# A change to a kernel

A Trainium2 kernel in raw Bass. Each change is traced through the code before it is run; then its result is given, and at the end why.

## The inputs

From the reference program:

~~~python
D_MODEL = 2048
BATCH = 1
SEQ = 256
DEPTH = 2
N_EVEN = (DEPTH + 1) // 2
N_ODD = DEPTH // 2
N_MEM = 256
ROPE_THETA = 500000.0
ROT_FRAC = 4
EPS = 1e-6
Q_BLOCK = 128
MLA_HEADS = 8
MLA_Q_RANK = 512
MLA_KV_RANK = 256
MLA_NOPE = 128
MLA_ROPE = 64
MLA_V = 128
MOBA_HEADS = 8
MOBA_DH = 128
MOBA_BLOCK = 256
MOBA_TOPK = 3
MOBA_QCHUNK = 32
SWA_HEADS = 16
SWA_KV_HEADS = 2
SWA_DH = 64
SWA_WINDOW = 128
DIL_HEADS = 6
DIL_DH = 128
DIL_PATTERNS = ((128, 1), (512, 4), (2048, 16))
MEM_HEADS = 4
MEM_DH = 128
MEMQ_W = MEM_HEADS * MEM_DH
EVEN_VW = MLA_HEADS * MLA_V + MOBA_HEADS * MOBA_DH + MEMQ_W
EVEN_SPLITS = (MLA_Q_RANK, MLA_KV_RANK, MLA_ROPE, 3 * MOBA_HEADS * MOBA_DH, MEMQ_W, EVEN_VW)
EVEN_IN = sum(EVEN_SPLITS)
ODD_VW = SWA_HEADS * SWA_DH + DIL_HEADS * DIL_DH + MEMQ_W
ODD_SPLITS = ((SWA_HEADS + 2 * SWA_KV_HEADS) * SWA_DH, 3 * DIL_HEADS * DIL_DH, MEMQ_W, ODD_VW)
ODD_IN = sum(ODD_SPLITS)
GRID_W = 64
CTX_LEN = 256
N_MIXERS = 2
N_LRU = (DEPTH + 1) // 2
def setup_inputs(seed=0):
    out = dict(first_inputs(seed))
    for name, value in second_inputs(seed + 1).items():
        if name != "x":
            out[name + "_2"] = value
    return out
def setup_inputs(seed=0):
    import zlib
    import numpy as np
    out = dict(_drawn_inputs(seed))
    spreads = {}
    factors = {'ev_norm_g': 8.0,
     'ev_q_norm_g': 8.0,
     'ev_kv_norm_g': 8.0,
     'ev_mem_norm_g': 8.0,
     'od_norm_g': 8.0,
     'od_sinks': 33.362,
     'od_mem_norm_g': 8.0,
     'final_norm_g': 2.807,
     'lru_conv_b_2': 3.117,
     'lru_gate_b_2': 25.695,
     'att_q_norm_2': 8.0,
     'att_k_norm_2': 8.0,
     'att_lambda_2': 6.981,
     'att_subln_2': 4.822}
    for name, (base, spread) in spreads.items():
        noise = np.random.default_rng([zlib.crc32(name.encode()), seed]).standard_normal(out[name].shape)
        drawn = base * np.exp(spread * noise) if base else spread * noise
        out[name] = __import__('jax').numpy.asarray(drawn.astype(out[name].dtype))
    for name, factor in factors.items():
        out[name] = (out[name] * factor).astype(out[name].dtype)
    return out
~~~

## The kernel

This version passes the check below. Parts that the changes do not touch are left out, as marked.

~~~python
import math
from contextlib import ExitStack
import numpy as np
import concourse.bass as bass
from concourse import mybir
F32 = mybir.dt.float32
F32R = mybir.dt.float32r
ACT = mybir.ActivationFunctionType
ALU = mybir.AluOpType
AX = mybir.AxisListType.X
P = 128
SEQ = 256
D = 2048
KT = D // P
TT = SEQ // P
EPS = 1e-6
NEG = -1e30
MLA_HEADS, MLA_QR, MLA_KVR, NOPE, ROPE, MLA_DV = 8, 512, 256, 128, 64, 128
# ... lines 19 to 22 left out
EV_CKV = MLA_QR
EV_KPE = EV_CKV + MLA_KVR
EV_LAT = EV_KPE + ROPE
# ... lines 26 to 40 left out
OD_IN = OD_GATE + OD_VW
EV_QA = EV_QKV
EV_KVA = EV_QA + MLA_HEADS * (NOPE + ROPE)
ATT_HEADS, ATT_DH = 16, 64
GROUPS = 4
LRU_C = 8.0
LAM_INIT = 0.8 - 0.6 * math.exp(-0.3 * 1)
CHUNK = 512
SLOTS = 8
HIS = 4
UNIT = 2 * CHUNK
CONSTS = {}
MASKW = P + SEQ
def _lay_consts():
    at = 0
# ... lines 56 to 62 left out
def shape_constants():
    out = np.zeros((P, NCONST), np.float32)
    def put(name, a):
        at, width = CONSTS[name]
# ... lines 67 to 108 left out
    def __init__(self, name, kind, q, k, v, gate, y0, mask, scale, mem=None, sink=None):
        self.name, self.kind, self.q, self.k, self.v, self.gate, self.y0 = name, kind, q, k, v, gate, y0
        self.mask, self.scale, self.mem, self.sink = mask, scale, mem, sink
# ... lines 112 to 114 left out
    def s_at(self, tt, kt=0):
# ... lines 116 to 140 left out
    after = {}
# ... lines 142 to 149 left out
def lay_turns(first, plan, units, mod_gaps):
    turns, at = [], 0
# ... lines 152 to 199 left out
POS = {unit: at for at, unit in enumerate(RING)}
assert len(POS) == len(RING)
UNIT0 = {stage: POS[stage, 0] for stage in ("od_out", "lru_in", "lru_out", "att_in", "att_out")}
LO_BY = []
SPLIT_BEFORE = []
# ... lines 205 to 263 left out
    return ("ev_b", 4 + i // 2) if h is MOBA else ("od_b", 6 if h is DIL else 2)
ROPES = ("kpe", "moba0", "moba1", "mla", "swa0", "swa1", "dil")
def roped(name):
    return ROPES.index(name) + 1
YT = [("ev", p, 4 + j % 4) for j, p in enumerate((8, 9, 4, 5, 6, 7))] + [("ev", p, 6 + p % 2) for p in range(4)] \
# ... lines 269 to 275 stand in the diff
        def sb(name, shape, dtype=F32, owner=ctx):
            return owner.enter_context(nc.sbuf_tensor(name, shape, dtype))
        def sem(name):
            return ctx.enter_context(nc.semaphore(name))
        PS = ctx.enter_context(nc.psum_tensor("ps", [P, 8, CHUNK], F32))
        X = sb("x_res", [P, TT, D])
# ... lines 282 to 287 left out
        ST = sb("stats", [P, 9, 4])
        HS = sb("head_stats", [P, 2, 16])
        SC = sb("scalars", [P, 512])
# ... lines 291 to 306 left out
        BUF = sb("second_block", [P, 17536])
        FTH = sb("features_hi", [P, KT, 2 * SEQ], F32R)
        FTL = sb("features_lo", [P, KT, 2 * SEQ], F32R)
        def raw(U, n=UNIT):
            return RA[:, U % SLOTS, 0:n]
        def high(U, n=UNIT):
            return WH[:, SPLIT_BEFORE[U] % HIS, 0:n]
        def low(U, n=UNIT):
            return WL[:, U % SLOTS, 0:n]
        def const(name):
            at, width = CONSTS[name]
# ... lines 318 to 322 left out
        def at(v, i=None, per=0):
            return v if i is None else i * per + v
# ... lines 325 to 333 left out
        HE = HB[:, 0:TT * EV_W].rearrange("p (t c) -> p t c", c=EV_W)
        HO = HB[:, 0:TT * OD_IN].rearrange("p (t c) -> p t c", c=OD_IN)
        MEMX = MEMB[:].rearrange("p (t d) -> p t d", t=TT)
        GR = GRB[:].rearrange("p (v c) -> p v c", c=P)
        HQ = AR[:, 0:TT * EV_LAT].rearrange("p (t c) -> p t c", c=EV_LAT)
# ... lines 339 to 347 left out
        S = a_s.rearrange("p (a c) -> p a c", a=2)
# ... lines 349 to 351 left out
        NM, LS, RL, ES, SN = (HS[:, :, j:j + 2] for j in (0, 2, 4, 6, 8))
        XN, CN, CX = (BUF[:, j * TT * D:(j + 1) * TT * D].rearrange("p (t d) -> p t d", t=TT) for j in range(3))
        FG = BUF[:, 12288:12288 + D]
        TMP_B = BUF[:, 14336:16384].rearrange("p (j c) -> p j c", j=4)
        YL = BUF[:, 0:KT * 2 * SEQ].rearrange("p (k s) -> p k s", s=2 * SEQ)
        l_xc, l_gw, l_ri, SG, l_hs, LAF, LWF = carve(BUF, 8192, (1024, 1024, 2048, 512, 1024, 1024, 1024))
        XC = l_xc.rearrange("p (b c s) -> p b c s", b=2, c=2)
        GW = l_gw.rearrange("p (b j d) -> p b j d", b=2, j=4)
        RI = l_ri.rearrange("p (j s) -> p j s", j=4)
        HSC = l_hs.rearrange("p (d s) -> p d s", d=2)
        LTMP = l_hs
        LA = LAF.rearrange("p (d s) -> p d s", d=2)
        LW = LWF.rearrange("p (d s) -> p d s", d=2)
        LTAB = SC[:, 164:164 + 18 * 12].rearrange("p (k j) -> p k j", j=12)
# ... lines 366 to 372 stand in the diff
        def DIAG(j):
            first = (16384 if j < 8 else D) + (j % 2) * 512
            return BUF[:, first:first + 512].rearrange("p (k d) -> p k d", k=4)
        d_qk, d_v, d_g, d_y, d_qkt, d_e, d_pt, d_os = carve(BUF, 0, (3072, 2048, 1024, 4096, 3072, 2048, 1024, 1024))
# ... lines 377 to 384 left out
        DSQ = BUF[:, 13312:16384]
        DT1, DT2 = d_qkt[:, 0:512], d_qkt[:, 512:1024]
        DS48, DS8 = SC[:, 0:48], SC[:, 48:56]
        DYH, DYL = FTH[:, :, 0:SEQ], FTL[:, :, 0:SEQ]
        s_const, s_consta, s_rows, s_mem, s_x, s_bc, s_ctx, s_fg, s_cx2, s_out = map(sem, (
            "const_loaded", "first_const_loaded", "vector_rows_loaded", "mem_loaded", "x_loaded", "bcast_loaded",
            "ctx_loaded", "final_g_loaded", "ctx_loaded_again", "out_stored"))
        s_w = [sem(f"weights_landed{j}") for j in range(SLOTS)]
        s_hi, s_lo, s_lop, s_wused = map(sem, ("weights_hi", "weights_lo_by_vector", "weights_lo_by_gpsimd", "weight_units_used"))
        s_vt, s_vec, s_cond, s_cs = map(sem, ("vectors_transposed", "vectors_ready", "cond_hi", "cond_ready"))
        s_sq, s_sqc, s_ms, s_rt, s_rs = map(sem, ("squares_summed", "chunk_squares_summed", "mean_square", "root_taken", "rstd_ready"))
        s_xn, s_xt, s_tmp, s_xh, s_xl = map(sem, ("rows_normalized", "rows_transposed", "features_scaled", "features_hi", "features_lo"))
        s_gd, s_ge, s_rh, s_re = map(sem, ("chunk_first_tile_done", "chunk_evicted", "residual_gated", "residual_added"))
        s_rope, s_kpe, s_kpt = map(sem, ("rope_done", "kpe_transposed", "kpe_ready"))
        s_kd, s_kdt, s_kts, s_t1, s_qk, s_sc, s_sm, s_mx, s_ex, s_pt, s_pe, s_o, s_rl, s_ys, s_yt, s_yh, s_ye = map(sem, (
            "swa_keys_doubled", "swa_keys_transposed", "swa_keys_ready", "head_qk_transposed", "head_qk_ready", "head_scores",
            "head_masked", "head_max", "head_exp", "head_p_transposed", "head_p_ready", "head_out", "head_recip", "head_y",
            "y_pair_transposed", "y_pair_hi", "y_pair_lo"))
# ... lines 403 to 410 stand in the diff
            "lru_ix", "lru_b", "lru_scan", "lru_sum", "lru_y", "lru_block_vectors"))
        s_yhi, s_ylo = map(sem, ("y_hi", "y_lo"))
        s_dg, s_gb, s_gbe = map(sem, ("gate_diag", "gate_bcast", "gate_bcast_ready"))
        s_dqe, s_dstep, s_tstep, s_pstep, s_dm, s_dp0, s_qn = map(sem, (
            "diff_chunk_evicted", "diff_head_step", "diff_tail_step", "diff_prep_step", "diff_qk_ms", "diff_qk_root", "diff_qk_normal"))
        s_e1, s_e2, s_e3, s_e4, s_e5, s_e8, s_e9, s_e10, s_e11, s_oe = map(sem, (
            "diff_qk_transposed", "diff_qk_ready", "diff_scores", "diff_max", "diff_exp", "diff_weights",
            "diff_w_transposed", "diff_w_ready", "diff_o", "diff_o_ready"))
        s_om, s_or, s_oy, s_dyt, s_dye = map(sem, ("diff_o_ms", "diff_o_root", "diff_y", "diff_y_transposed", "diff_y_ready"))
# ... lines 420 to 427 left out
        def landed(U, i=None, per=0):
            return at(16 * (U // SLOTS + 1), i, 16 * per // SLOTS)
        def lo_made(U, i=None, per=0, turns=0):
            pool, before = LO_BY[U]
            return s_lop if pool else s_lo, at(before + 1 - turns * per, i, per)
        def raw_free(U, i=None, per=0, turns=0):
            return s_wused, at(U + 1 - turns * per, i, per)
        @block.sync
        def _(sp):
# ... lines 437 to 447 left out
            def unit(U, w, k0, nk, col, n, i=None, per=0):
                dst = raw(U, nk * n).rearrange("p (k n) -> p k n", k=nk)
                cols = col if i is None else sp.snap(col)
# ... lines 451 to 473 left out
            for U, (stage, u) in enumerate(RING[:FIRST_LOOPED]):
                weights(U, stage, u)
                if U == 3:
                    sp.dma_start(X[:], t["x"].rearrange("b (t p) d -> p (b t) d", p=P)).then_inc(s_x, 16)
# ... lines 478 to 480 left out
            def lru_units(i):
                loop = i is not None
                for b in range(2):
                    n = sp.snap(i * 2 + b) if loop else b
                    for part in range(2):
                        for half in range(2):
                            U = UNIT0["lru_in"] + b * 4 + part * 2 + half
                            unit(U, lw, half * 8, 8, i * 256 + (part * D + b * P) if loop else part * D + b * P, P, i, 8 if loop else 0)
                    if loop:
                        sp.wait_ge(s_gt, i * 2 + b - 1)
                    else:
                        sp.wait_ge(s_xn, 1)
                    for d in range(2):
                        for g in range(2):
                            sp.dma_start(GW[:, b, d * 2 + g, :], gwv[:, d, g, bass.ds(n, 1), :]).then_inc(s_gw[b], 16)
# ... lines 496 to 513 left out
            for c in range(4):
                sp.wait_ge(s_re, RES0["att_out"] + c + 1)
                sp.dma_start(ov[:, :, c * CHUNK:(c + 1) * CHUNK], X[:, :, c * CHUNK:(c + 1) * CHUNK]).then_inc(s_out, 16)
            sp.wait_ge(s_out, 64)
        @block.tensor
        def _(pe):
            def split_ready(U, i=None, per=0):
                pe.wait_ge(*lo_made(U, i, per))
            def multiply(U, k0, nk, kt, n, tiles, x, i=None, per=0, hold=None, order=None, tile_done=None):
# ... lines 523 to 534 left out
                mm.then_inc(s_wused, 1)
# ... lines 536 to 539 left out
            def xt(k, m):
                cols = slice(k * SEQ + m * P, k * SEQ + (m + 1) * P)
# ... lines 542 to 557 left out
            fills = [0]
            def to_features(rows, first=0, count=8, before=None):
                for j in range(first, first + count):
                    q = fills[0]
                    if q >= 4:
                        pe.wait_ge(s_tmp, q - 3)
                    if before is not None:
                        before(j)
                    for k in range(2):
                        for tt in range(TT):
                            col = (k * TT + tt) * P
                            mm = pe.transpose(PS[:, 4 + q % 4, col:col + P], rows(tt, 2 * j + k), ident)
                    mm.then_inc(s_xt, 1)
                    fills[0] += 1
            def tiles_of(rows):
                return lambda tt, k: rows[:, tt, k * P:(k + 1) * P]
            def features_ready(ahead=0):
                pe.wait_ge(s_xl, fills[0] - ahead)
            MB = 3
            def fill_mod(u):
                m, j = divmod(u, 8)
                U = POS["mod", u]
# ... lines 580 to 697 left out
            def mem1(k, m):
                cols = slice(k * SEQ + m * P, k * SEQ + (m + 1) * P)
# ... lines 700 to 723 left out
            pe.wait_ge(s_tmp, FEATURES_LAT + 3)
# ... lines 725 to 770 left out
            def x_added(c):
                return lambda j: pe.wait_ge(s_re, RES0["ev_out"] + c + 1)
# ... lines 773 to 777 left out
            def x_ready(u):
                pe.wait_ge(s_xl, FEATURES_OD + u + 1)
# ... lines 780 to 785 left out
            pe.wait_ge(s_re, RES0["ev_out"] + 4)
# ... lines 787 to 796 left out
            def od_out(u):
                c, j = divmod(u, 9)
                hold = None
                if u == 0:
                    hold = {1: (s_ge, evicted("od_c", 0))}
                elif j == 0:
                    hold = {m: (s_re, RES0["od_out"] + c - 1) for m in range(TT)} if c >= 2 else {0: (s_ye, len(YT)), 1: (s_modd, N_MOD)}
                multiply(POS["od_out", u], 2 * j, 2, 18, CHUNK, [(m, 2 * (c % 2) + m) for m in range(TT)], xt, hold=hold)
            for p in range(9):
                pe.wait_ge(s_ye, YT_AT["od", p] + 1)
                od_out(p)
                for q in (range(3, 5), range(5, 7), range(7, 9))[p] if p < 3 else ():
                    if q == 3:
                        pe.wait_ge(s_ge, evicted("od_c", 0))
                    if q >= 7:
                        pe.wait_ge(s_ys, 2 * (q + 15))
# ... lines 813 to 850 stand in the diff
                pe.wait_ge(s_dg, j + 1)
                for k in range(4):
                    mm = pe.matmul(PS[:, bank, k * P:(k + 1) * P], ONES, DIAG(j)[:, k, :], start=True, stop=True)
                mm.then_inc(s_gb, 1)
            def ft(k, m):
                return FTH[:, k, m * P:(m + 1) * P], FTL[:, k, m * P:(m + 1) * P]
# ... lines 857 to 861 left out
            pe.wait_ge(s_sg, KT + 1)
            product("lru_out", 0, KT, CHUNK, all_tiles(0), lru_y)
            pe.wait_ge(s_gs, KT + 2)
# ... lines 865 to 867 left out
            product("lru_out", 1, KT, CHUNK, all_tiles(1), ft)
            for c in range(2, 4):
                pe.wait_ge(s_re, RES0["lru_out"] + c - 1)
                product("lru_out", c, KT, CHUNK, all_tiles(c), ft)
            pe.wait_ge(s_re, RES0["att_out"])
# ... lines 873 to 875 left out
            def att_unit(i, u):
                part, v = divmod(u, 8)
# ... lines 878 to 952 left out
            pe.wait_ge(s_xn, 3)
            to_features(tiles_of(XN), 0, 4)
            lat = fills[0] - 4
            for u in range(8):
                if u < 4:
                    to_features(tiles_of(XN), 4 + u, 1)
                if u == 0:
                    pe.wait_ge(s_re, RES0["att_out"])
                pe.wait_ge(s_xl, lat + u + 1)
                att_unit(-1, u)
                if u == 4:
                    pe.wait_ge(s_xn, 4)
# ... lines 965 to 987 left out
            last = GROUPS - 1
# ... lines 989 to 1009 left out
        def _(act):
# ... lines 1011 to 1020 left out
            def his(stage, units, n=UNIT, i=None, per=0):
                for u in units:
                    hi(UNIT0[stage] + u, n, i, per)
            made = [0]
            def hi_to(end):
                for s in range(made[0], end):
                    U = SPLIT_UNITS[s]
                    hi(U, unit_width(*RING[U]))
                made[0] = max(made[0], end)
            def squares(r, rows, junk):
                for j, row in enumerate(rows):
                    if SQUARED[r] - len(rows) + j:
                        act.wait_ge(s_sq, SQUARED[r] - len(rows) + j)
                    act.activation(junk[:, 0:row.shape[-1]], row, ACT.Square, accum_out=ST[:, r, j:j + 1]).then_inc(s_sq, 1)
            sums = [0]
            def chunk_squares(tiles, sums_of, c, junk):
                for tt in range(TT):
                    if sums[0]:
                        act.wait_ge(s_sqc, sums[0])
                    act.activation(junk, tiles[:, tt, c * CHUNK:(c + 1) * CHUNK], ACT.Square, accum_out=sums_of[:, tt, c:c + 1]).then_inc(s_sqc, 1)
                    sums[0] += 1
            def root(r, n):
                act.wait_ge(s_ms, r + 1)
                act.activation(ST[:, r, 0:n], ST[:, r, 0:n], ACT.Sqrt).then_inc(s_rt, 1)
            fills = [0]
            def scale_features(scale, shift, tmp, first=0, count=8):
                for j in range(first, first + count):
                    q = fills[0]
                    fills[0] += 1
                    act.wait_ge(s_xt, q + 1)
                    if q >= 4:
                        act.wait_ge(s_xl, q - 3)
                    for k in range(2):
                        ins = act.activation(tmp[:, q % 4, k * SEQ:(k + 1) * SEQ], PS[:, 4 + q % 4, k * SEQ:(k + 1) * SEQ], ACT.Identity,
                                             scale=scale(2 * j + k), bias=0.0 if shift is None else shift(2 * j + k))
                    ins.then_inc(s_tmp, 1)
            def evict(stage, c):
                act.wait_ge(s_gd, EVICTED.index((stage, c)) + 1)
                r, j0, n, silu = {"mkv0": 0, "mkv1": 0, "ev_a": 1, "ev_b": 1, "uq": 2, "ukv": 2, "od_b": 3, "od_c": 3}[stage], 0, CHUNK, False
                cols = slice(c * CHUNK, (c + 1) * CHUNK)
                if stage in ("mkv0", "mkv1"):
                    rows = MKV[:, 0 if stage == "mkv0" else 1]
                elif stage == "ev_a":
                    rows, cols, n = HQ, slice(EV_CKV, EV_LAT) if c else slice(0, MLA_QR), EV_LAT - EV_CKV if c else MLA_QR
                elif stage == "ev_b":
                    rows, silu = HE, c >= EV_GATE // CHUNK
                elif stage == "uq":
                    rows, cols = HE, slice(EV_QA + c * CHUNK, EV_QA + (c + 1) * CHUNK)
                elif stage == "ukv":
                    rows, j0, cols = HE, 2, slice(EV_KVA + c * CHUNK, EV_KVA + (c + 1) * CHUNK)
                elif stage == "od_b":
                    rows, silu = HO, c >= OD_GATE // CHUNK
                else:
                    rows, silu, n, cols = HO, True, OD_IN % CHUNK, slice(OD_IN // CHUNK * CHUNK, OD_IN)
                if stage in ("uq", "od_b"):
                    act.wait_ge(s_rs, r + 1)
                for m in range(TT):
                    if m:
                        act.wait_ge(s_wused, multiplied(stage, c))
                    act.activation(rows[:, m, cols], PS[:, BANKS[stage, c][m], 0:n], ACT.Silu if silu else ACT.Copy,
                                   scale=ST[:, r, j0 + m:j0 + m + 1]).then_inc(s_ge, 1)
            def follow(units):
                for unit in units:
                    U = POS[unit]
                    if U in LAST_OF:
                        evict(*LAST_OF[U])
                    hi_to(split_behind(U))
# ... lines 1088 to 1115 left out
            def token_tiles(rows):
                return [rows[:, tt, :] for tt in range(TT)]
# ... lines 1118 to 1131 left out
            act.wait_ge(s_lam, 1)
            act.activation(SC[:, 0:32], SC[:, 0:32], ACT.Exp, scale=-1.0)
            act.activation(SC[:, 64:66], SC[:, 64:66], ACT.Exp).then_inc(s_exl, 1)
            hi_to(12)
            scale_features(gvec("od_mem_norm_g"), None, TMP_X, 4, 4)
            act.wait_ge(s_rs, 2)
# ... lines 1138 to 1152 left out
            for j, (first, end) in enumerate(((0, MLA_QR), (0, MLA_QR), (EV_CKV, EV_KPE), (EV_CKV, EV_KPE))):
                act.wait_ge(s_sq, SQUARED[1] + j)
                act.activation(JUNK_LAT[:, 0:end - first], HQ[:, j % 2, first:end], ACT.Square, accum_out=ST[:, 2, j:j + 1]).then_inc(s_sq, 1)
# ... lines 1156 to 1181 left out
            act.wait_ge(s_re, RES0["od_out"])
# ... lines 1183 to 1192 left out
            for p in range(3, 9, 2):
                follow([("od_out", (p - 3) // 2)])
                y_hi_of("od", p)
                y_hi_of("od", p + 1)
            follow([("od_out", u) for u in range(3, 6)])
            act.dma_start(CX, t["ctx_2"].rearrange("b (t p) d -> p (b t) d", p=P)).then_inc(s_ctx, 16)
            act.dma_start(FG, t["final_norm_g"].unsqueeze(0).to_broadcast([P, D])).then_inc(s_fg, 16)
# ... lines 1200 to 1229 stand in the diff
                for k in range(first, first + count):
                    act.copy(dest[:, k, :], src[:, k, :]).then_inc(s_yhi, 1)
            def lru_block(b, ahead, i=None):
                n = lambda plus: b + plus if i is None else i * 2 + (b + plus)
                act.wait_ge(s_gt, n(1))
                act.wait_ge(s_y, n(2))
                for j in range(4):
                    act.activation(RI[:, j, :], PS[:, 4 + j, :], ACT.Sigmoid, bias=BV[:, b % 2, 5 + j:6 + j])
                act.activation(SG, PS[:, 2 + b % 2, :], ACT.Sigmoid).then_inc(s_sg, 1)
                if ahead is None:
                    y_hi(0, 4, FTH, YL)
                act.wait_ge(s_sg, n(2))
                for d in range(2):
                    act.activation(LA[:, d, :], RI[:, 2 * d, :], ACT.Exp, scale=BV[:, b % 2, 9 + d:10 + d])
# ... lines 1244 to 1249 left out
                act.activation(LWF, LWF, ACT.Sqrt, scale=-1.0).then_inc(s_sqr, 1)
# ... lines 1251 to 1263 left out
            act.wait_ge(s_y, KT + 2)
            y_hi(KT - 1, 1, FTH, YL)
            act.dma_start(CX, t["ctx_2"].rearrange("b (t p) d -> p (b t) d", p=P)).then_inc(s_cx2, 16)
# ... lines 1267 to 1270 left out
            def lru_squares(c):
                act.wait_ge(s_re, RES0["lru_out"] + c + 1)
# ... lines 1273 to 1279 left out
            act.wait_ge(s_re, RES0["lru_out"] + 4)
            chunk_squares(X, SQL, 3, BUF[:, 7680:8192])
            root(7, 2)
            act.wait_ge(s_re, RES0["lru_out"] + 5)
# ... lines 1284 to 1290 left out
            def take_chunk(i, part, dest, tiles, bank, silu=False):
                act.wait_ge(s_wused, i * 32 + (UNIT0["att_in"] + 32 + 8 * part + 8))
# ... lines 1293 to 1295 left out
            def exponentials(i, s):
                act.wait_ge(s_e4, i * 8 + (s + 1))
                for c in range(2):
                    ins = act.activation(DE[:, s % 2, c, :], PS[:, 4 + c, :], ACT.Exp, bias=NM[:, s % 2, c:c + 1],
                                         accum_out=LS[:, s % 2, c:c + 1])
# ... lines 1301 to 1304 left out
            def outputs_root(i):
                act.wait_ge(s_om, i + 1)
                act.activation(DS8, DS8, ACT.Sqrt).then_inc(s_or, 1)
# ... lines 1308 to 1317 left out
            def projections_behind(i, heads):
# ... lines 1319 to 1324 left out
                act.activation(DS48, DS48, ACT.Sqrt).then_inc(s_dp0, 1)
# ... lines 1326 to 1352 left out
            last = GROUPS - 1
# ... lines 1354 to 1375 left out
        def _(dve):
            steps = [0]
            def link(ins):
                steps[0] += 1
                ins.then_inc(s_dve, 1)
                dve.wait_ge(s_dve, steps[0])
# ... lines 1382 to 1389 left out
            def lo_to(end):
                for s in range(made[0], end):
                    U = SPLIT_UNITS[s]
                    lo(U, unit_width(*RING[U]))
                made[0] = max(made[0], end)
            def mean_square(r, widths):
                dve.wait_ge(s_sq, SQUARED[r])
                first = 0
                for n, width in widths:
                    ins = dve.tensor_scalar(ST[:, r, first:first + n], ST[:, r, first:first + n], 1.0 / width, EPS, ALU.mult, ALU.add)
                    first += n
                ins.then_inc(s_ms, 1)
            def mean_square_of_chunks(r, sums_of, summed):
                dve.wait_ge(s_sqc, summed)
                link(dve.tensor_reduce(ST[:, r, 0:TT], sums_of, AX, ALU.add))
                dve.tensor_scalar(ST[:, r, 0:TT], ST[:, r, 0:TT], 1.0 / D, EPS, ALU.mult, ALU.add).then_inc(s_ms, 1)
            def rstd(r, n):
                dve.wait_ge(s_rt, r + 1)
                dve.reciprocal(ST[:, r, 0:n], ST[:, r, 0:n]).then_inc(s_rs, 1)
            fills = [0]
            def split_features(dest_hi, dest_lo, tmp, first=0, count=8, off=0):
                for j in range(first, first + count):
                    q = fills[0]
                    fills[0] += 1
                    dve.wait_ge(s_tmp, q + 1)
                    src, h = tmp[:, q % 4, :], dest_hi(j + off)
                    if len(h.shape) == 3:
                        src = src.rearrange("p (k s) -> p k s", k=2)
                    dve.tensor_copy(h, src).then_inc(s_xh, 1)
                    dve.wait_ge(s_xh, q + 1)
                    dve.tensor_tensor(out=dest_lo(j + off), in0=src, in1=h.bitcast(F32), op=ALU.subtract).then_inc(s_xl, 1)
            def rope(name, x, table, rot, lead):
                tab = const(table).rearrange("p (t z c) -> p t z c", t=TT, z=2)
                half = rot // 2
# ... lines 1424 to 1426 left out
                def part(v, first, end):
                    return v[:, :, :, first:end] if len(lead) == 2 else v[:, :, first:end]
# ... lines 1429 to 1451 left out
            def mod_columns(m, bank=3):
# ... lines 1453 to 1455 left out
                sums = PS[:, bank, 0:8].rearrange("p (k w) -> p k w", w=2)
                dve.tensor_tensor(out=MODT[:, layer, 4 * c:4 * c + 4, :], in0=sums, in1=GT[:, first:first + 4].unsqueeze(2).to_broadcast([P, 4, 2]),
                                  op=ALU.add).then_inc(s_modd, 1)
            def ropes_behind(stage, u):
                heads = lambda H, first, end, c: (lambda tt: H[:, tt, first:end].rearrange("p (h c) -> p h c", c=c))
                if (stage, u) in (("ev_b", 8 * 4 + 7), ("ev_b", 8 * 5 + 7)):
                    half = u // 8 - 4
# ... lines 1463 to 1482 left out
            def follow(units):
                for unit in units:
                    lo_to(split_behind(POS[unit] - 1))
                    ropes_behind(*unit)
            def y_lo_of(layer, p):
                j = YT_AT[layer, p]
                cols = slice(2 * p * SEQ, (2 * p + 2) * SEQ)
                dve.wait_ge(s_yh, j + 1)
                dve.tensor_tensor(out=ATL[:, cols], in0=PS[:, YT[j][2], :], in1=ATH[:, cols].bitcast(F32), op=ALU.subtract).then_inc(s_ye, 1)
            def head_turn(turn):
# ... lines 1493 to 1531 left out
                for a in range(2):
                    dve.wait_ge(s_o, n0 + a + 1)
                    if h.pair:
                        dve.tensor_tensor(out=LS[:, a, :], in0=LS[:, a, :], in1=ES[:, a, :], op=ALU.add).then_inc(s_l2, 1)
                        dve.wait_ge(s_l2, 2 * i + h.sink + a + 1)
                    dve.reciprocal(RL[:, a, :], LS[:, a, :]).then_inc(s_rl, 1)
# ... lines 1538 to 1575 left out
            dve.tensor_reduce(SC[:, 64:66], LVP.rearrange("p (z c) -> p z c", z=2), AX, ALU.add).then_inc(s_lam, 1)
# ... lines 1577 to 1581 left out
            dve.wait_ge(s_exl, 1)
# ... lines 1583 to 1603 left out
            dve.sem_inc(s_ltab, 1)
# ... lines 1605 to 1664 left out
            for l in range(2):
                for w in range(2):
                    j = 2 * l + w
                    dve.scalar_tensor_tensor(out=MSC[:, 16 * j:16 * j + 16], in0=MODT[:, l, KT:2 * KT, w], scalar=1.0,
                                             in1=vec("norm_g_2", 16 * l, 16), op0=ALU.add, op1=ALU.mult).then_inc(s_msc, 1)
            def normalized(dest, rows, r):
                dve.wait_ge(s_rs, r + 1)
                for tt in range(TT):
                    ins = dve.tensor_scalar(dest[:, tt, :], rows[:, tt, :], ST[:, r, tt:tt + 1], None, ALU.mult)
                ins.then_inc(s_xn, 1)
            O = SPLIT_BEFORE[UNIT0["od_out"]]
            lo_to(O + 13)
            residual_add("od_out", 0)
            lo_to(O + 18)
            mean_square(4, [(2, D)])
            lo_to(O + 22)
            residual_add("od_out", 1)
            rstd(4, 2)
# ... lines 1683 to 1704 stand in the diff
                dve.wait_ge(s_bv, n(1))
                u = PS[:, b, :].rearrange("p (c s) -> p c s", c=2)
                xc = XC[:, b, :, :]
                taps = BV[:, b, :]
                dve.tensor_scalar(xc, u, taps[:, 2:3], taps[:, 4:5], ALU.mult, ALU.add).then_inc(s_cv, 1)
                for step, (j, first, end) in enumerate(((0, 2, SEQ), (1, 1, SEQ), (3, 0, SEQ - 1))):
                    dve.wait_ge(s_cv, n(0) * 3 + (step + 1))
                    ins = dve.scalar_tensor_tensor(out=xc[:, :, first:end], in0=u[:, :, first + j - 2:end + j - 2], scalar=taps[:, j:j + 1],
                                                   in1=xc[:, :, first:end], op0=ALU.mult, op1=ALU.add)
                    ins.then_inc(s_cv if step < 2 else s_xc, 1)
            def decays(n, b):
# ... lines 1716 to 1718 left out
                dve.scalar_tensor_tensor(out=LWF, in0=LTMP, scalar=1.0, in1=LWF, op0=ALU.add, op1=ALU.mult).then_inc(s_w2, 1)
                dve.tensor_tensor(out=SG, in0=PS[:, 2 + b, :], in1=SG, op=ALU.mult).then_inc(s_gs, 1)
            def recur(n):
# ... lines 1722 to 1725 left out
                scan = lambda h, first, end, step, h0: dve.tensor_tensor_scan(
                    out=HSC[:, h, first:end][:, ::step], data0=LA[:, h, first:end][:, ::step], data1=LW[:, h, first:end][:, ::step],
                    initial=h0, op0=ALU.mult, op1=ALU.add)
# ... lines 1729 to 1733 left out
                dve.tensor_tensor(out=HSC[:, 0, :], in0=HSC[:, 0, :], in1=HSC[:, 1, :], op=ALU.add).then_inc(s_hsum, 1)
                dve.wait_ge(s_hsum, n(1))
                y = YL[:, n(0), :] if isinstance(n(0), int) else YL[:, bass.ds(n(0), 1), :].squeeze(1)
                dve.tensor_tensor(out=y, in0=HSC[:, 0, :], in1=SG, op=ALU.mult).then_inc(s_y, 1)
            def y_lo(first, count, dest_hi, dest_lo, src, base):
                for k in range(first, first + count):
                    dve.wait_ge(s_yhi, base + k + 1)
                    dve.tensor_tensor(out=dest_lo[:, k, :], in0=src[:, k, :], in1=dest_hi[:, k, :].bitcast(F32),
# ... lines 1742 to 1750 stand in the diff
                    conv(block_n(b + 1, i), 1 - b)
                    recur(block_n(b, i))
            decays(block_n(KT - 2), 0)
            conv(block_n(KT - 1), 1)
            recur(block_n(KT - 2))
            los("lru_out", range(0, 4))
            y_lo(0, 4, FTH, FTL, YL, 0)
            decays(block_n(KT - 1), 1)
            recur(block_n(KT - 1))
            y_lo(4, KT - 5, FTH, FTL, YL, 0)
            los("lru_out", range(4, 6))
            y_lo(KT - 1, 1, FTH, FTL, YL, 0)
# ... lines 1763 to 1768 left out
            def gated_residual(stage, c, used, tiles, gates, bank, rows, scratch, again=0):
                cols = slice(c * CHUNK, (c + 1) * CHUNK)
                q = RES0[stage] + c + again
                dve.wait_ge(s_wused, used)
                dve.wait_ge(s_gbe, rows)
                dve.wait_ge(s_re, q)
# ... lines 1775 to 1777 left out
                dve.wait_ge(s_rh, q + 1 - RES0["lru_out"])
# ... lines 1779 to 1781 left out
                ins.then_inc(s_re, 1)
            def lru_residual(c, first=0, count=4, again=0):
                tiles = [CX[:, 0, :], CX[:, 1, :], X[:, 0, :], X[:, 1, :]][first:first + count]
                gated_residual("lru_out", c, multiplied("lru_out", c), tiles, [G_CTX, G_CTX, G_LAT, G_LAT][first:first + count],
                               4 * ((c + 1) % 2) + first, 8, BUF[:, 0:2048], again)
            for j in range(2):
                gate_diagonals(j, 0, 0)
            los("lru_out", range(6, 12))
# ... lines 1790 to 1792 left out
            lru_residual(0)
            los("lru_out", range(12, 16))
            for c in range(2, 4):
                los("lru_out", range(8 * c, 8 * c + 4))
                lru_residual(c - 1)
# ... lines 1798 to 1808 stand in the diff
            axial = const("axial").rearrange("p (t z a y f) -> p t z a y f", t=TT, z=2, a=2, y=2)
            PER_HEADS, PER_TAIL, PER_PREP = 8 * 3, 5, 12
            def linker(s, i, per):
                done = [0]
                def link(ins):
                    done[0] += 1
                    ins.then_inc(s, 1)
                    dve.wait_ge(s, i * per + done[0])
                return link, done
            def att_lo(i, units):
                for u in units:
                    lo(UNIT0["att_in"] + 32 + u if not isinstance(i, int) else UNIT0["att_in"] + 32 * (i + 1) + u, UNIT,
                       None if isinstance(i, int) else i, 32)
            def maxima(i, s):
                dve.wait_ge(s_e3, i * 8 + (s + 1))
                dve.tensor_reduce(NM[:, s % 2, :], PS[:, 4:6, :], AX, ALU.max, negate=True).then_inc(s_e4, 1)
            def combine(i, s, link):
# ... lines 1826 to 1830 left out
                dve.scalar_tensor_tensor(out=DE[:, a, 0, :], in0=DE[:, a, 0, :], scalar=RL[:, a, 0:1], in1=DE[:, a, 1, :],
                                         op0=ALU.mult, op1=ALU.add).then_inc(s_e8, 1)
# ... lines 1833 to 1837 left out
            def outputs_square(i, link):
# ... lines 1839 to 1841 left out
                dve.tensor_scalar(DS8, DS8, 1.0 / P, EPS, ALU.mult, ALU.add).then_inc(s_om, 1)
# ... lines 1843 to 1850 left out
            def qk_square(i, link):
# ... lines 1852 to 1854 left out
                dve.tensor_scalar(DS48, DS48, 1.0 / ATT_DH, EPS, ALU.mult, ALU.add).then_inc(s_dm, 1)
# ... lines 1856 to 1920 left out
            last = GROUPS - 1
# ... lines 1922 to 1957 left out
        def _(pool):
            def weights_lo(U, i=None):
                pool.wait_ge(s_hi, at(SPLIT_BEFORE[U] + 1, i, 8))
                pool.tensor_tensor(out=low(U), in0=raw(U), in1=high(U).bitcast(F32),
# ... lines 1962 to 1968 left out
                pool.tensor_copy(BV[:, b, :], LTAB[:, n, :] if isinstance(n, int) else LTAB[:, bass.ds(n, 1), :].squeeze(1)).then_inc(s_bv, 1)
            def lru_ix(b, i=None):
                pool.wait_ge(s_sg, at(b + 2, i, 2))
                for d in range(2):
# ... lines 1973 to 1978 stand in the diff
            for b in range(2):
                for u in range(4):
                    weights_lo(UNIT0["lru_in"] + 4 * b + u)
            with pool.Fori(0, KT // 2 - 1) as i:
                for b in range(2):
                    lru_ix(b, i)
                    for u in range(4):
                        weights_lo(UNIT0["lru_in"] + 4 * b + 8 + u, i)
                    pool.wait_ge(s_y, i * 2 + (b + 3))
# ... lines 1988 to 2009 left out
~~~

## The check

Each version is built for the chip and then run in the instruction-level simulator with its race detector on. The run must end, and the outputs must be finite and agree with the reference within bounds. A version can fail by a data race, a semaphore race, a deadlock, NaN or inf, wrong values, a read of memory that it has not written, or a refusal by the build. The simulator fills memory that was never written with NaN and refuses most reads of bytes that still belong to an earlier tile.

## Change 1, to the kernel above

~~~diff
--- before.py
+++ after.py
@@ -269,7 +269,8 @@
     + [("od", p, (0, 4, 5, 2, 4, 5, 2, 4, 5)[p]) for p in range(9)]
 YT_AT = {(layer, p): j for j, (layer, p, _) in enumerate(YT)}
 RES0 = {"ev_out": 0, "od_out": 4, "lru_out": 8, "att_out": 13}
-FEATURES_LAT, FEATURES_OD = 24, 27
+FEATURES_LAT, FEATURES_OD, FEATURES_CTX = 24, 27, 35
+CTX_BEHIND = {28: (4,), 30: (5,), 32: (6,), 34: (7, 2), 35: (0, 1, 3)}
 def build(nc, t, consts, out):
     ctx = ExitStack()
     with ctx:
@@ -366,7 +367,8 @@
         BV = SC[:, 380:404].rearrange("p (b j) -> p b j", b=2)
         NSINK = SC[:, 404:436].rearrange("p (h t) -> p h t", t=TT)
         NLAM = SC[:, 436:437]
-        SQX, SQL, SQC = (SC[:, j:j + 8].rearrange("p (t c) -> p t c", t=TT) for j in (72, 56, 64))
+        SQX, SQL, SQC, SQG = (SC[:, j:j + 8].rearrange("p (t c) -> p t c", t=TT) for j in (72, 56, 64, 80))
+        XG, JUNK_C = XN, BUF[:, 16384:16384 + CHUNK]
         MSC = SC[:, 440:504]
         G_LAT, G_CTX, G_ATT = BUF[:, 12288:14336], BUF[:, 14336:16384], BUF[:, 0:D]
         ONES = BUF[:, 17408:17536]
@@ -403,8 +405,9 @@
         s_sk, s_sk2, s_l2 = map(sem, ("sink_shifted", "sink_max", "sink_added"))
         s_mods, s_modt, s_modd, s_msc = map(sem, ("mod_rows_ready", "mod_summed", "mod_ready", "mod_scale_ready"))
         s_dve = sem("vector_step")
-        s_lam, s_exl, s_ltab, s_xf = map(sem, ("lru_decay_ready", "lru_exp_ready", "lru_table_ready", "x_final"))
-        SQUARED = np.cumsum([2, 2, 4, 2, 2, 0, 2]).tolist()
+        s_lam, s_exl, s_ltab, s_xg, s_xn0, s_xn1 = map(sem, (
+            "lru_decay_ready", "lru_exp_ready", "lru_table_ready", "x_times_final_g", "rows0_chunk_normalized", "rows1_chunk_normalized"))
+        SQUARED = np.cumsum([2, 2, 4, 2, 2]).tolist()
         s_gw = [sem(f"gate_weights_landed{b}") for b in range(2)]
         s_cv, s_xc, s_gt, s_sg, s_gs, s_ab, s_w2a, s_w2, s_sqr, s_ix, s_b, s_sn, s_hsum, s_y, s_bv = map(sem, (
             "lru_conv_tap", "lru_conv", "lru_gates", "lru_sigmoids", "lru_silu", "lru_a", "lru_a2", "lru_1ma2", "lru_sqrt",
@@ -813,38 +816,82 @@
                     y_transposes_of("od", q)
                 if p == 2:
                     sum_mod(N_MOD - 1)
-            for u in range(9, 36):
+            for u in range(9, 27):
                 od_out(u)
-            pe.wait_ge(s_re, RES0["lru_out"])
             pe.wait_ge(s_xn, 1)
-            to_features(tiles_of(CN))
-            pe.wait_ge(s_xn, 2)
-            to_features(tiles_of(XN))
-            with pe.Fori(0, KT // 2) as i:
+            assert fills[0] == FEATURES_CTX
+            for u in range(27, 36):
+                od_out(u)
+                for j in CTX_BEHIND.get(u, ()):
+                    to_features(tiles_of(CN), j, 1)
+            def lru_first(part, half, lat):
+                U = UNIT0["lru_in"] + part * 2 + half
+                split_ready(U)
+                if not lat:
+                    pe.wait_ge(s_xl, FEATURES_CTX + (4 if half else 8))
+                    if part == 0:
+                        pe.wait_ge(s_re, RES0["od_out"] + 3)
+                    else:
+                        pe.wait_ge(s_re, RES0["od_out"] + 4)
+                tokens = slice(lat * SEQ, (lat + 1) * SEQ)
+                for k in range(8):
+                    kk = half * 8 + k
+                    if lat:
+                        pe.wait_ge(s_xl, FEATURES_CTX + 8 + kk // 2 + 1)
+                    for j, (W, x) in enumerate(((high(U), FTH), (high(U), FTL), (low(U), FTH))):
+                        mm = pe.matmul(PS[:, part * 2, tokens], W[:, k * P:(k + 1) * P], x[:, kk, tokens],
+                                       start=(kk == (0 if lat else 8) and j == 0), stop=(kk == (KT - 1 if lat else 7) and j == 2))
+                if lat:
+                    mm.then_inc(s_wused, 1)
+            def lru_normal(c):
+                pe.wait_ge(s_xn0, c + 1)
+                pe.wait_ge(s_xn1, c + 1)
+                to_features(tiles_of(XN), 2 * c, 2)
+            lru_first(0, 1, 0)
+            lru_first(1, 1, 0)
+            lru_first(0, 0, 0)
+            lru_normal(0)
+            lru_first(1, 0, 0)
+            lru_normal(1)
+            lru_normal(2)
+            lru_first(0, 0, 1)
+            lru_normal(3)
+            lru_first(0, 1, 1)
+            lru_first(1, 0, 1)
+            lru_first(1, 1, 1)
+            def lru_gates(b, i=None):
+                n = lambda plus: at(b + plus, i, 2)
+                pe.wait_ge(s_xc, n(3))
+                pe.wait_ge(s_gw[b], at(64, i, 64))
+                pe.wait_ge(s_sg, n(1))
+                for j in range(4):
+                    mm = pe.matmul(PS[:, 4 + j, :], GW[:, b, j, :], XC[:, b, :, :].rearrange("p c s -> p (c s)"),
+                                   start=True, stop=True)
+                mm.then_inc(s_gt, 1)
+            def lru_products(b, i=None):
+                n = lambda plus: at(b + plus, i, 2)
+                pe.wait_ge(s_xc, n(1))
+                for part in range(2):
+                    if part:
+                        pe.wait_ge(s_gs, n(1))
+                    for half in range(2):
+                        U = UNIT0["lru_in"] + b * 4 + part * 2 + half
+                        split_ready(U, i, 8)
+                        for k in range(8):
+                            w = slice(k * P, (k + 1) * P)
+                            kk = half * 8 + k
+                            for j, (W, x) in enumerate(((high(U), FTH), (high(U), FTL), (low(U), FTH))):
+                                mm = pe.matmul(PS[:, part * 2 + b, :], W[:, w], x[:, kk, :],
+                                               start=(kk == 0 and j == 0), stop=(kk == KT - 1 and j == 2))
+                        mm.then_inc(s_wused, 1)
+            features_ready()
+            lru_gates(0)
+            lru_products(1)
+            lru_gates(1)
+            with pe.Fori(1, KT // 2) as i:
                 for b in range(2):
-                    n = lambda plus: i * 2 + (b + plus)
-                    pe.wait_ge(s_xc, n(1))
-                    for part in range(2):
-                        if part:
-                            pe.wait_ge(s_gs, n(1))
-                        for half in range(2):
-                            U = UNIT0["lru_in"] + b * 4 + part * 2 + half
-                            split_ready(U, i, 8)
-                            features_ready(0 if half else 4)
-                            for k in range(8):
-                                w = slice(k * P, (k + 1) * P)
-                                kk = half * 8 + k
-                                for j, (W, x) in enumerate(((high(U), FTH), (high(U), FTL), (low(U), FTH))):
-                                    mm = pe.matmul(PS[:, part * 2 + b, :], W[:, w], x[:, kk, :],
-                                                   start=(kk == 0 and j == 0), stop=(kk == KT - 1 and j == 2))
-                            mm.then_inc(s_wused, 1)
-                    pe.wait_ge(s_xc, n(3))
-                    pe.wait_ge(s_gw[b], i * 64 + 64)
-                    pe.wait_ge(s_sg, n(1))
-                    for j in range(4):
-                        mm = pe.matmul(PS[:, 4 + j, :], GW[:, b, j, :], XC[:, b, :, :].rearrange("p c s -> p (c s)"),
-                                       start=True, stop=True)
-                    mm.then_inc(s_gt, 1)
+                    lru_products(b, i)
+                    lru_gates(b, i)
             def gate_row(j, bank, held):
                 if held:
                     pe.wait_ge(s_gbe, held)
@@ -1200,30 +1247,48 @@
             O = SPLIT_BEFORE[UNIT0["od_out"]]
             hi_to(O + 13)
             act.wait_ge(s_ctx, 16)
-            squares(4, token_tiles(CX), BUF[:, 0:D])
+            squares(4, token_tiles(CX), BUF[:, 14336:16384])
             hi_to(O + 18)
             root(4, 2)
             act.wait_ge(s_sq, SQUARED[4])
-            for c, end in enumerate((22, 31, 36)):
-                hi_to(O + end)
+            def x_squares(c):
                 act.wait_ge(s_re, RES0["od_out"] + c + 1)
-                chunk_squares(X, SQX, c, BUF[:, 0:CHUNK])
-            his("lru_in", range(0, 4))
-            act.wait_ge(s_re, RES0["lru_out"])
-            chunk_squares(X, SQX, 3, BUF[:, 0:CHUNK])
-            root(5, 2)
+                chunk_squares(X, SQX, c, JUNK_C)
+            def xg_squares(c):
+                act.wait_ge(s_xg, c + 1)
+                chunk_squares(XG, SQG, c, JUNK_C)
+            hi_to(O + 22)
+            x_squares(0)
+            xg_squares(0)
+            hi_to(O + 31)
+            x_squares(1)
+            xg_squares(1)
             mod_scale = lambda j: (lambda k: MSC[:, 16 * j + k:16 * j + k + 1])
             mod_shift = lambda l, w: (lambda k: MODT[:, l, k, w:w + 1])
             act.wait_ge(s_msc, 4)
-            scale_features(mod_scale(1), mod_shift(0, 1), TMP_B)
-            act.wait_ge(s_sqc, sums[0])
-            for tt in range(TT):
-                act.wait_ge(s_xf, tt + 1)
-                if tt:
-                    act.wait_ge(s_sq, SQUARED[6] - 1)
-                act.activation(BUF[:, 0:D], X[:, tt, :], ACT.Square, accum_out=ST[:, 6, tt:tt + 1]).then_inc(s_sq, 1)
-            root(6, 2)
-            scale_features(mod_scale(0), mod_shift(0, 0), TMP_B)
+            for u in range(27, 36):
+                follow([("od_out", u)])
+                for j in CTX_BEHIND.get(u, ()):
+                    scale_features(mod_scale(1), mod_shift(0, 1), TMP_B, j, 1)
+                if u == 28:
+                    x_squares(2)
+                if u == 30:
+                    xg_squares(2)
+            x_squares(3)
+            xg_squares(3)
+            act.wait_ge(s_ms, 6)
+            act.activation(ST[:, 5, 0:4], ST[:, 5, 0:4], ACT.Sqrt).then_inc(s_rt, 2)
+            act.wait_ge(s_rt, 6)
+            def rows1_normalized(c):
+                cols = slice(c * CHUNK, (c + 1) * CHUNK)
+                act.activation(XN[:, 1, cols], XG[:, 1, cols], ACT.Copy, scale=ST[:, 5, 3:4]).then_inc(s_xn1, 1)
+            rows1_normalized(0)
+            rows1_normalized(1)
+            scale_features(mod_scale(0), mod_shift(0, 0), TMP_B, 0, 2)
+            rows1_normalized(2)
+            scale_features(mod_scale(0), mod_shift(0, 0), TMP_B, 2, 2)
+            rows1_normalized(3)
+            scale_features(mod_scale(0), mod_shift(0, 0), TMP_B, 4, 4)
             his("lru_in", range(4, 8))
             act.sem_inc(s_sg, 1)
             def y_hi(first, count, dest, src):
@@ -1683,22 +1748,43 @@
             normalized(CN, CX, 4)
             lo_to(O + 31)
             residual_add("od_out", 2)
-            lo_to(O + 36)
+            part = lambda T, c: (lambda j: T[:, 2 * j:2 * j + 2, c * SEQ:(c + 1) * SEQ])
+            for u in range(27, 36):
+                lo_to(min(O + u + HIS, O + 36))
+                for j in CTX_BEHIND.get(u, ()) if u < 35 else ():
+                    split_features(part(FTH, 0), part(FTL, 0), TMP_B, j, 1)
             residual_add("od_out", 3)
-            mean_square_of_chunks(5, SQX, 4 * TT)
-            rstd(5, 2)
-            dve.wait_ge(s_rs, 6)
-            dve.wait_ge(s_fg, 16)
+            last = slice(3 * CHUNK, 4 * CHUNK)
+            dve.wait_ge(s_xg, 3)
+            dve.wait_ge(s_re, RES0["od_out"] + 4)
             for tt in range(TT):
-                ins = dve.scalar_tensor_tensor(out=X[:, tt, :], in0=X[:, tt, :], scalar=ST[:, 5, tt:tt + 1], in1=FG,
-                                               op0=ALU.mult, op1=ALU.mult)
-                ins.then_inc(s_xf, 1)
-            part = lambda T, c: (lambda j: T[:, 2 * j:2 * j + 2, c * SEQ:(c + 1) * SEQ])
-            split_features(part(FTH, 0), part(FTL, 0), TMP_B)
-            mean_square(6, [(2, D)])
-            rstd(6, 2)
-            normalized(XN, X, 6)
-            split_features(part(FTH, 1), part(FTL, 1), TMP_B)
+                ins = dve.tensor_tensor(out=XG[:, tt, last], in0=X[:, tt, last], in1=FG[:, last], op=ALU.mult)
+            ins.then_inc(s_xg, 1)
+            for j in CTX_BEHIND[35]:
+                split_features(part(FTH, 0), part(FTL, 0), TMP_B, j, 1)
+            a, q, of_g = ST[:, 5, 0:2], ST[:, 5, 2:4], ST[:, 6, 0:2]
+            dve.wait_ge(s_sqc, 8 * TT)
+            dve.tensor_reduce(of_g, SQG, AX, ALU.add)
+            link(dve.tensor_reduce(a, SQX, AX, ALU.add))
+            link(dve.tensor_scalar(a, a, 1.0 / D, EPS, ALU.mult, ALU.add))
+            link(dve.reciprocal(a, a))
+            link(dve.tensor_tensor(out=of_g, in0=of_g, in1=a, op=ALU.mult))
+            link(dve.tensor_scalar(of_g, of_g, 1.0 / D, EPS, ALU.mult, ALU.add))
+            link(dve.reciprocal(of_g, of_g))
+            dve.tensor_tensor(out=q, in0=of_g, in1=a, op=ALU.mult).then_inc(s_ms, 2)
+            dve.wait_ge(s_rt, 6)
+            dve.sem_inc(s_rs, 2)
+            def rows0_normalized(c):
+                cols = slice(c * CHUNK, (c + 1) * CHUNK)
+                dve.tensor_scalar(XN[:, 0, cols], XG[:, 0, cols], ST[:, 5, 2:3], None, ALU.mult).then_inc(s_xn0, 1)
+            rows0_normalized(0)
+            rows0_normalized(1)
+            split_features(part(FTH, 1), part(FTL, 1), TMP_B, 0, 2)
+            rows0_normalized(2)
+            split_features(part(FTH, 1), part(FTL, 1), TMP_B, 2, 2)
+            rows0_normalized(3)
+            split_features(part(FTH, 1), part(FTL, 1), TMP_B, 4, 4)
+            dve.sem_inc(s_xn, 1)
             dve.memset(ONES, 1.0)
             def conv(n, b):
                 dve.wait_ge(s_wused, n(0) * 4 + (UNIT0["lru_in"] + 2))
@@ -1742,9 +1828,12 @@
                                       op=ALU.subtract).then_inc(s_ylo, 1)
             def block_n(b, i=None):
                 return lambda plus: b + plus if i is None else i * 2 + (b + plus)
-            for s, n in ((s_xc, 2), (s_gs, 2), (s_y, 2)):
+            for s, n in ((s_xc, 2), (s_gs, 2)):
                 dve.sem_inc(s, n)
             conv(block_n(0), 0)
+            for tt in range(TT):
+                ins = dve.scalar_tensor_tensor(out=X[:, tt, :], in0=X[:, tt, :], scalar=ST[:, 5, tt:tt + 1], in1=FG, op0=ALU.mult, op1=ALU.mult)
+            ins.then_inc(s_y, 2)
             with dve.Fori(0, KT // 2 - 1) as i:
                 for b in range(2):
                     decays(block_n(b, i), b)
@@ -1798,11 +1887,11 @@
                 los("lru_out", range(8 * c + 4, 8 * c + 8))
             los("att_in", range(0, 4))
             lru_residual(3, 2, 2)
-            mean_square_of_chunks(7, SQL, 8 * TT + 3 * TT)
+            mean_square_of_chunks(7, SQL, 15 * TT)
             lru_residual(3, 0, 2, 1)
             rstd(7, 2)
             normalized(XN, X, 7)
-            mean_square_of_chunks(8, SQC, 12 * TT)
+            mean_square_of_chunks(8, SQC, 16 * TT)
             split_features(part(FTH, 1), part(FTL, 1), TMP_B)
             rstd(8, 2)
             normalized(CN, CX, 8)
@@ -1973,6 +2062,13 @@
                     ins = pool.tensor_tensor(out=RI[:, 2 * d + 1, :], in0=RI[:, 2 * d + 1, :],
                                              in1=XC[:, b % 2, :, :].rearrange("p c s -> p (c s)"), op=ALU.mult)
                 ins.then_inc(s_ix, 1)
+            pool.wait_ge(s_fg, 16)
+            for c in range(3):
+                cols = slice(c * CHUNK, (c + 1) * CHUNK)
+                pool.wait_ge(s_re, RES0["od_out"] + c + 1)
+                for tt in range(TT):
+                    ins = pool.tensor_tensor(out=XG[:, tt, cols], in0=X[:, tt, cols], in1=FG[:, cols], op=ALU.mult)
+                ins.then_inc(s_xg, 1)
             pool.wait_ge(s_ltab, 1)
             for b in range(2):
                 block_vectors(b, b)
~~~

### Trace

1. Hunks in order.
- Tables: `FEATURES_CTX = 35` and `CTX_BEHIND`.
- Views: `SQG` at SC[80:88], `XG` = `XN` (BUF 0:4096), `JUNK_C` at BUF 16384:16896.
- Semaphores: `s_xf` goes; `s_xg`, `s_xn0`, `s_xn1` come; `SQUARED` is shortened.
- PE: CN transposes between od_out units 27 to 35, `lru_first`, `lru_normal`, and a loop from 1.
- ACT: new squares, one Sqrt over four columns, and row-1 normalizing.
- DVE: splits between lo units, algebra for the second norm, row-0 normalizing, and the X scaling moved behind `conv(0)` with `s_y` += 2.
- Counts become 15*TT and 16*TT. Pool writes XG chunks 0 to 2.

2. Feature counts. `FEATURES_OD` is 27 and od uses eight fills, so the assert needs 35. The order on PE is 4,5,6,7,2,0,1,3, taking q = 35..42. ACT walks the same dictionary. DVE walks it for u<35 and then `CTX_BEHIND[35]`, which gives the same order. The first four are j = 4..7, so `s_xl` >= 39 covers kk 8..15 for half 1. Half 0 waits for 43, which is all eight.

3. PSUM banks. Chunk 3 of od_out uses banks 2 and 3; transposes use 4+q%4, that is banks 4 to 7. Each transpose waits `s_tmp` >= q-3. `lru_first` writes bank 0 after `s_re` >= 7 (chunk 2, banks 0 and 1, read) and bank 2 after `s_re` >= 8 (chunk 3 read). Both orders close.

4. Could a start flag destroy the context sums? By the Trainium skill's PSUM page, a first matmul clears the written bits of the whole bank, though not the data. In bank 0 the context group runs kk 8..15 (start at 8), then 0..7 (stop at 7), before the latent group starts at kk=0 in columns 256:512. In bank 2, (1,1,0) and (1,0,0) both precede (1,0,1). No open group is cleared.

5. Weight units. Only latent calls increment `s_wused`, in the order U0, U0+1, U0+2, U0+3, and each context read comes earlier on PE. `conv(0)` waits U0+2, reached after (0,1,1), when bank 0 is complete. All four WH slots hold lru_in 0..3 together, which matches HIS=4.
   Who makes their high parts, with `his("lru_in", range(0, 4))` gone? ACT's `follow` calls `hi_to(split_behind(U))`. The body of `split_behind` is left out. DVE's `lo_to(min(O + u + HIS, O + 36))` caps at the end of od_out, consistent with `follow` at 35 reaching O+40, but the printed lines do not prove it.

6. Deadlock walk. PE waits `s_xn` >= 1 after unit 26; `normalized(CN, CX, 4)` precedes DVE's `lo_to(O + 31)` and needs only root 4, which ACT issued after `hi_to(O + 18)`. At u=28 DVE makes lo of unit 31, then waits `s_tmp` 36. ACT reaches it after unit 28 is used, and PE issues that transpose right after unit 28. ACT's `x_squares(2)` needs `s_re` 7, done before DVE's loop. `xg_squares(2)` needs Pool's third increment, which needs `s_re` 7 and `s_fg`. At u=32 lo of unit 35 needs the high part made behind unit 31. No cycle appears.

7. The tail of od_out. DVE does residual 3 after the split of j=2 (q=39). PE has issued q = 40..42, needing `s_tmp` 37..39. ACT scales them needing at most `s_xl` 39, while 40 splits are done. DVE writes the last XG chunk and then splits 0,1,3. ACT's `x_squares(3)` and `xg_squares(3)` then run, giving 16 increments of `s_sqc`, which equals 8*TT.

8. `s_xg` has two incrementing engines. DVE waits for 3 before its own increment, so values 1 to 3 are Pool's and 4 is DVE's. Pool waits `s_fg`, and DVE's first FG read follows `s_xg` 3. FG is therefore loaded for both.

9. Algebra. a = 1/(mean x² + eps). The second mean is a·mean((xg)²)+eps; its reciprocal times a is q. After Sqrt, columns 0:2 are the first rstd and 2:4 the product of both. Row 0 takes column 2 and row 1 takes column 3. XN = XG·sqrt(q) is right. The chain is linked by `s_dve`; the unlinked reduce into `of_g` is ahead of a waited DVE instruction in a strict FIFO.

10. Norm counters. `s_ms` goes 5 to 7 and ACT waits 6. `s_rt` goes 5 to 7 and both waits are for 6. `s_rs` goes 5 to 7. Norm 7 then brings each to 8, and its waits are r+1 = 8. `s_xn` gets its second count by `sem_inc`, so the later 3 and 4 keep their meaning. Is an increment of 2 on a compute instruction legal? The Trainium skill's overview says compute semaphores step by 1, but gives no refusal message; the printed passing code uses 2 only through `sem_inc`. This remains a small doubt.

11. Latent pipeline. Transposes q = 43,44 wait `s_tmp` 40,41; q = 45,46 wait 42,43; q = 47,48 wait 44,45. ACT scales j 0,1 after rows1 chunks 0 and 1, and j 2,3 after chunk 2. `lru_first(0,0,1)` needs up to `s_xl` 47, that is j 0..3, which DVE splits before `rows0_normalized(3)`. Then q = 49,50 need 46,47, and ACT can scale q=47 (`s_xl` 44) at once. `lru_first(0,1,1)` needs up to 51. This ends without a block.

12. In-place XG to XN. ACT's squares of both rows are complete, since `s_ms` 6 follows `s_sqc` 16. DVE writes row 0 and ACT row 1, after `s_rt` 6. PE waits both chunk semaphores before transposing columns 0:512 for c=0 and 1536:2048 for c=3. Ordered.

13. Moved X scaling. It reads FG (12288:14336) while SG starts at 12288, HSC at 12800, and LA at 13824. ACT's `lru_block` waits `s_y` >= 2 before SG, and that increment now sits on the second scaling instruction. HSC is DVE's, written behind its wait for ACT's `s_ab`, which ACT raises only after its `s_y` wait; Pool's ix waits `s_sg` 2. TMP_B against LA and LW is covered too, because the splits precede the scaling. X readers in ACT and Pool ended behind `s_sqc` 16. GW's load at 9216 waits `s_xn` 1, after CX was last read.

14. LRU loop. `lru_gates(0)` needs `s_xc` 3 (2 by `sem_inc`, 1 by conv), `s_gw[0]` 64, and `s_sg` 1, which ACT gives after all scaling of banks 4 to 7. `lru_products(1)` uses banks 1 and 3, with `s_xc` 2 and `s_gs` 2. At i=1, b=0 the values are 2+1 and 2+3, with lo at 8 more; at i=7 they follow the old loop. Thus exactly trip 0 is peeled.

15. Junk. The CX squares write TMP_B, and `act.wait_ge(s_sq, SQUARED[4])` comes before its next use. `JUNK_C` writes are chained by `s_sqc` and clear of ONES at 17408. The counts 11+4=15 and 12+4=16 agree. What earlier tensors lie under BUF 14336:16896, under SC[80:88], and under FTH/FTL during od_out chunk 3 is left out; ATH and ATL are defined in lines left out. Transposes issued behind units 28, 30, 32 and 34 order the early splits behind those units only, so an overlap with later units cannot be excluded there.

16. Weighing. No printed line gives a fault. The riskiest new access is the early split into FTH/FTL beside od_out's remaining reads. The next is the FG read beside SG, closed by `ins.then_inc(s_y, 2)` and ACT's `s_y` wait. Were the first to fail, it would be a data race. The forecast is a pass, with doubt on the unseen layout.

Verdict before the run: it passes the check (chance of passing: 76 in 100).

### Result

The version passed the check. It also gave the right result on a Trainium2 chip.

## Why change 1 passed

A near version failed with a data race:

~~~text
RaceCondition: Single-core race (core 0)
READ(second_block) without proper synchronization with prior op WRITE(second_block) which is DVE instruction #987, but this READ is only synchronized with DVE instructions through #986.
Prior Instruction I-16477 : DVE TensorTensor wait:S[residual_added]>=8 out=[dt.float32@second_block_set+1536:[[17536, 128], [1, 512]]] in=[dt.float32@x_res_set+1536:[[4096, 128], [1, 512]], dt.float32@second_block_set+13824:[[17536, 128], [1, 512]]] op=AluOpType.mult 
[cut]
~~~

From that version to this one:

~~~diff
--- before.py
+++ after.py
@@ -1756,10 +1756,9 @@
             residual_add("od_out", 3)
             last = slice(3 * CHUNK, 4 * CHUNK)
-            dve.wait_ge(s_fg, 16)
+            dve.wait_ge(s_xg, 3)
             dve.wait_ge(s_re, RES0["od_out"] + 4)
             for tt in range(TT):
                 ins = dve.tensor_tensor(out=XG[:, tt, last], in0=X[:, tt, last], in1=FG[:, last], op=ALU.mult)
-            dve.wait_ge(s_xg, 3)
-            dve.sem_inc(s_xg, 1)
+            ins.then_inc(s_xg, 1)
             for j in CTX_BEHIND[35]:
                 split_features(part(FTH, 0), part(FTL, 0), TMP_B, j, 1)
@@ -1830,9 +1829,10 @@
             def block_n(b, i=None):
                 return lambda plus: b + plus if i is None else i * 2 + (b + plus)
-            for s, n in ((s_xc, 2), (s_gs, 2), (s_y, 2)):
+            for s, n in ((s_xc, 2), (s_gs, 2)):
                 dve.sem_inc(s, n)
             conv(block_n(0), 0)
             for tt in range(TT):
-                dve.scalar_tensor_tensor(out=X[:, tt, :], in0=X[:, tt, :], scalar=ST[:, 5, tt:tt + 1], in1=FG, op0=ALU.mult, op1=ALU.mult)
+                ins = dve.scalar_tensor_tensor(out=X[:, tt, :], in0=X[:, tt, :], scalar=ST[:, 5, tt:tt + 1], in1=FG, op0=ALU.mult, op1=ALU.mult)
+            ins.then_inc(s_y, 2)
             with dve.Fori(0, KT // 2 - 1) as i:
                 for b in range(2):
~~~

The place most easily broken is the last chunk of `XG`, which DVE writes and ACT then squares behind `act.wait_ge(s_xg, c + 1)`. What keeps it right is `ins.then_inc(s_xg, 1)` on the second `tensor_tensor`: the count of 4 arrives only when that write has completed.

The near version raised the count with a separate `dve.sem_inc(s_xg, 1)`. Its message names a DVE TensorTensor writing `second_block` from 1536, 512 columns wide, with FG read at 13824: row 0 of that chunk. A READ was synchronized with DVE only through #986, while the write is #987. The reader is not printed; ACT's square of `XG` row 0 in `xg_squares(3)` is the likely one.

The deciding rule is in the Trainium skill's PSUM page: a sequencer instruction waits only for earlier ones to be dispatched, so the increment belongs on the producing instruction. The message agrees.

`dve.wait_ge(s_xg, 3)` moved ahead of the writes. It keeps DVE's increment last and, through Pool's `pool.wait_ge(s_fg, 16)`, covers the FG read.

The second hunk treats the `X` scaling alike. `ins.then_inc(s_y, 2)` makes ACT's `act.wait_ge(s_y, n(2))` cover the FG read before `SG` overwrites 12288 onward. The near version's early `sem_inc` left that unordered by the printed lines; no message shows it.

The trace in hindsight. The forecast was right. Step 8 fixed who raises `s_xg` and in what order, and step 13 closed the FG read against `SG`; steps 8 and 12 never said that the increment rides on the writing instruction, which is the point the near version lacked. Step 10's doubt about an increment of 2 on a compute instruction is settled: it built and ran in the simulator and gave the right result on the chip. Step 5 (`split_behind`) and step 15 (what lies under FTH/FTL, SC[80:88] and BUF 14336:16896) rested on left-out lines; the simulator reported no race there.

To carry over. When a change hands a buffer from one engine to another, check that the semaphore increment sits on the last instruction that writes or reads it, or on a later compute instruction of the same engine, or behind a wait or an explicit drain that covers that instruction, not on a separate `sem_inc` ahead of it or behind it with no such wait or drain between.
